# A change to a kernel

A Trainium2 kernel in Tile. Each change is traced through the code before it is run; then its result is given, and at the end why.

## The inputs

From the reference program:

~~~python
D_MODEL = 1024
BATCH = 1
SEQ = 512
DEPTH = 1
GM_GROUPS = 4
GM_DIM = 128
GM_WIDTH = GM_GROUPS * GM_DIM
GM_CHUNK = 128
GDN_HEADS = 4
GDN_DK = 128
GDN_DV = 128
GDN_QK_WIDTH = GDN_HEADS * GDN_DK
GDN_V_WIDTH = GDN_HEADS * GDN_DV
GDN_CONV = 4
GDN_CHUNK = 64
D_MIX = GM_WIDTH + GDN_V_WIDTH
IN_SPLITS = (GM_WIDTH, 2 * GM_WIDTH, 2 * GM_WIDTH + GDN_QK_WIDTH, 2 * GM_WIDTH + 2 * GDN_QK_WIDTH, 2 * GM_WIDTH + 2 * GDN_QK_WIDTH + GDN_V_WIDTH, 2 * GM_WIDTH + 2 * GDN_QK_WIDTH + 2 * GDN_V_WIDTH, 2 * GM_WIDTH + 2 * GDN_QK_WIDTH + 2 * GDN_V_WIDTH + GDN_HEADS)
IN_COLS = IN_SPLITS[-1] + GDN_HEADS
N_EXPERTS = 32
TOP_K = 4
D_FF = D_MODEL
SWIGLU_LIMIT = 7.0
SWIGLU_ALPHA = 1.702
MOE_BLOCK = 256
N_MOD = 6
EPS = 1e-6
kernel_name = 'hybrid_gmlp_gdn_moe_adaln'
_drawn_inputs = setup_inputs
def setup_inputs(seed: int = 0) -> dict:
    key = jax.random.key(seed)
    ks = jax.random.split(key, 24)
    L, D = DEPTH, D_MODEL
    def nrm(k, shape, s):
        return s * jax.random.normal(k, shape, jnp.float32)
    return {
        'x': nrm(ks[0], (BATCH, SEQ, D), 1.0),
        'c': nrm(ks[1], (BATCH, D), 1.0),
        'w_ada': nrm(ks[2], (L, D, N_MOD * D), 0.5 * D ** -0.5),
        'b_ada': nrm(ks[3], (L, N_MOD * D), 0.02),
        'norm1_w': 1.0 + nrm(ks[4], (L, D), 0.05),
        'w_in': nrm(ks[5], (L, D, IN_COLS), D ** -0.5),
        'gm_vnorm_w': 1.0 + nrm(ks[6], (L, GM_GROUPS, GM_DIM), 0.05),
        'gm_w_spatial': nrm(ks[7], (L, GM_GROUPS, GM_CHUNK, GM_CHUNK), GM_CHUNK ** -0.5),
        'gm_b_spatial': 1.0 + nrm(ks[8], (L, GM_GROUPS, GM_CHUNK), 0.1),
        'gdn_conv_w': nrm(ks[9], (L, GDN_CONV, 2 * GDN_QK_WIDTH + GDN_V_WIDTH), GDN_CONV ** -0.5),
        'gdn_a_log': jnp.log(jax.random.uniform(ks[10], (L, GDN_HEADS), jnp.float32, 1.0, 16.0)),
        'gdn_dt_bias': jnp.log(jnp.expm1(jax.random.uniform(ks[11], (L, GDN_HEADS), jnp.float32, 1e-3, 1e-1))),
        'gdn_onorm_w': 1.0 + nrm(ks[12], (L, GDN_DV), 0.05),
        'w_out': nrm(ks[13], (L, D_MIX, D), D_MIX ** -0.5),
        'norm2_w': 1.0 + nrm(ks[14], (L, D), 0.05),
        'w_router': nrm(ks[15], (L, D, N_EXPERTS), D ** -0.5),
        'b_router': nrm(ks[16], (L, N_EXPERTS), 0.01),
        'w_gu': nrm(ks[17], (L, N_EXPERTS, D, 2 * D_FF), D ** -0.5),
        'b_gu': nrm(ks[18], (L, N_EXPERTS, 2 * D_FF), 0.02),
        'w_down': nrm(ks[19], (L, N_EXPERTS, D_FF, D), D_FF ** -0.5),
        'b_down': nrm(ks[20], (L, N_EXPERTS, D), 0.02),
        'norm_f_w': 1.0 + nrm(ks[21], (D,), 0.05),
    }
def setup_inputs(seed=0):
    import zlib
    import numpy as np
    out = dict(_drawn_inputs(seed))
    spreads = {}
    factors = {'norm1_w': 2.702,
     'gm_vnorm_w': 6.891,
     'gm_b_spatial': 2.859,
     'gdn_dt_bias': 3.218,
     'gdn_onorm_w': 5.553,
     'b_router': 36.959,
     'b_gu': 47.136,
     'b_down': 56.497,
     'norm2_w': 6.921}
    for name, (base, spread) in spreads.items():
        noise = np.random.default_rng([zlib.crc32(name.encode()), seed]).standard_normal(out[name].shape)
        drawn = base * np.exp(spread * noise) if base else spread * noise
        out[name] = jnp.asarray(drawn.astype(out[name].dtype))
    for name, factor in factors.items():
        out[name] = (out[name] * factor).astype(out[name].dtype)
    return out
~~~

## The kernel

This version passes the check below. Parts that the changes do not touch are left out, as marked.

~~~python
from contextlib import ExitStack
import concourse.bass as bass
import concourse.tile as tile
from concourse import mybir
F32 = mybir.dt.float32
F32R = mybir.dt.float32r
BF16 = mybir.dt.bfloat16
I32 = mybir.dt.int32
U32 = mybir.dt.uint32
AF = mybir.ActivationFunctionType
OP = mybir.AluOpType
AX = mybir.AxisListType
PSUM = bass.MemoryType.PSUM
DRAM = bass.MemoryType.DRAM
P = 128
SEQ = 512
D = 1024
KC = D // P
NT = SEQ // P
NE = 32
TOPK = 4
EPS = 1e-6
NEG = -1e30
COL_U, COL_GV, COL_Q, COL_K, COL_V, COL_Z, COL_AB = 0, 512, 1024, 1536, 2048, 2560, 3072
N_CHUNK = 8
CH = 64
CAP = 512
UNIT = 64
N_RING = 13
N_W = 4
N_STAGE = 2
N_MS = 3
N_EARLY = 8
SPLIT_BUFS = 3
POOL_EVERY = 1000
def row_bcast(src, offset, n, parts=P):
    return bass.AP(tensor=src.tensor, offset=src.offset + offset, ap=[[0, parts], [1, n]])
def hybrid_block(tc, x, c, w_ada, b_ada, norm1_w, w_in, gm_vnorm_w, gm_w_spatial, gm_b_spatial,
# ... lines 39 to 41 left out
    V, S, G, T = nc.vector, nc.scalar, nc.gpsimd, nc.tensor
    top = ExitStack()
    const = top.enter_context(tc.tile_pool(name="const", bufs=1, side="left"))
    r0 = top.enter_context(tc.tile_pool(name="r0", bufs=1, side="left"))
    ry = ExitStack()
    yp = ry.enter_context(tc.tile_pool(name="yp", bufs=1, side="right"))
    pps = ExitStack()
    psB = pps.enter_context(tc.tile_pool(name="psB", bufs=8, space=PSUM))
    def show(name, t):
        if dbg is not None and name in dbg:
            nc.gpsimd.dma_start(dbg[name], t)
    def mm(o, l, r, start=True, stop=True):
        T.matmul(o, l, r, start=start, stop=stop, skip_group_check=True)
    def bank(shape=None):
        return psB.tile(shape or [P, 512], F32, name="bank", tag="bank")
    def rsqrt(dst, src, pool):
        shp = [P, src.free_size()]
        a = pool.tile(shp, F32, name=f"rs{shp[1]}", bufs=2)
        y = pool.tile(shp, F32, name=f"ry{shp[1]}", bufs=2)
        V.tensor_scalar(a.bitcast(I32), src.bitcast(I32), 1, None, op0=OP.logical_shift_right)
        V.tensor_scalar(y.bitcast(I32), a.bitcast(I32), -1.0, 1597463007.0, op0=OP.mult, op1=OP.add)
        for i in range(3):
            V.scalar_tensor_tensor(a, y, -0.5, y, op0=OP.mult, op1=OP.mult)
            V.tensor_tensor(a, a, src, op=OP.mult)
            V.scalar_tensor_tensor(dst if i == 2 else y, a, 1.5, y, op0=OP.add, op1=OP.mult)
    pro = ExitStack()
    pp = pro.enter_context(tc.tile_pool(name="pro", bufs=1, side="right", reuse_waits="tile"))
    pre = ExitStack()
    pq = pre.enter_context(tc.tile_pool(name="pre", bufs=1, side="right"))
    vt = pq.tile([125, P], F32, name="vt")
# ... lines 72 to 78 left out
    xts = [pq.tile([P, D], F32, name=f"x{t}") for t in range(NT)]
# ... lines 80 to 82 left out
    def load_ada1(half):
        for k in range(KC):
            w = pq.tile([P, 2, 512], F32, name="ada1", bufs=12)
            nc.sync.dma_start(w, w_ada[0, k * P:(k + 1) * P, 0:2048].rearrange(
                "p (s h c) -> p s h c", s=2, h=2)[:, :, half, :])
            ada1[half, k] = w
    load_ada1(0)
    jp = pp.tile([P, P], I32, name="jp")
    G.iota(jp, pattern=[[1, P]], base=0, channel_multiplier=-1)
    ident = const.tile([P, P], F32, name="ident")
    V.tensor_scalar(ident, jp, 0.0, None, op0=OP.is_equal)
    ones = pp.tile([P, P], F32, name="ones")
# ... lines 95 to 98 left out
    cols = const.tile([P, 125], F32, name="cols")
    V.tensor_copy(cols, cols_ps)
    c_act = const.tile([P, KC], F32, name="c_act")
    S.activation(c_act, cols[:, 0:8], AF.Silu)
    n1c, n2c, onc, bac = cols[:, 8:16], cols[:, 16:24], cols[:, 72:73], cols[:, 73:121]
    def convc(j, blk):
        return cols[:, 24 + j * 12 + blk:25 + j * 12 + blk]
    def load_half(src, i, mul=None):
        nk = src.shape[0] // P // 2
        w = pp.tile([P, 1024], F32, name="w", bufs=N_STAGE)
        w3 = w.rearrange("p (k c) -> p k c", k=nk)
        nc.sync.dma_start(w3, src[i * nk * P:(i + 1) * nk * P, :].rearrange("(k p) c -> p k c", p=P))
        if mul is not None:
            G.tensor_tensor(w3, w3, mul, op=OP.mult)
        hi = pp.tile([P, 1024], F32R, name="whi", bufs=N_W)
        lo = pp.tile([P, 1024], F32R, name="wlo", bufs=N_W)
        S.activation(hi, w, AF.Copy)
        G.tensor_tensor(lo, w, hi.bitcast(F32), op=OP.subtract)
        return hi.rearrange("p (k c) -> p k c", k=nk), lo.rearrange("p (k c) -> p k c", k=nk)
    def w_cols(c0):
        return w_in[0, :, c0:c0 + 256]
    def w_mix(part, f):
        return w_out[0, part * 512:(part + 1) * 512, f * 512:(f + 1) * 512]
# ... lines 122 to 128 left out
    def ahead(n):
        while len(ready) < min(n_used[0] + n, len(order)):
            src, i = order[len(ready)]
            f = len(ready) - n_in
            g1f = (f // 2) % 2
            ready.append(load_half(src, i, g1row[:, None, g1f * 512:(g1f + 1) * 512].to_broadcast([P, 2, 512])
                                   if f >= 0 else None))
    def take():
        ahead(3)
        n_used[0] += 1
        return ready[n_used[0] - 1]
    def proj_half(ps, w, i, j):
        hi, lo = w
        js = slice(j * P, (j + 1) * P)
        n = 0
        for a, b in ((hi, hhi), (lo, hhi), (hi, hlo)):
            for k in range(4):
                mm(ps, a[:, k, js], b[:, i * 4 + k, :], start=i == 0 and n == 0, stop=i == 1 and n == 11)
                n += 1
    hT = r0.tile([P, KC, SEQ], F32, name="hT", tag="f16")
    ss = pq.tile([P, NT], F32, name="ss")
    sq = pq.tile([P, D], F32, name="sq")
# ... lines 151 to 163 left out
    sel2 = const.tile([P, 2], F32, name="sel2")
    V.tensor_tensor(sel2[:, 0:1], ident[:, 0:1], ident[:, 32:33], op=OP.add)
    V.tensor_tensor(sel2[:, 1:2], ident[:, 64:65], ident[:, 96:97], op=OP.add)
    g1row = pp.tile([P, D], F32, name="g1row")
    g2f = r0.tile([P, D], F32, name="g2f")
    sh1 = const.tile([P, KC], F32, name="sh1")
    s1 = const.tile([P, KC], F32, name="s1")
    hhi = yp.tile([P, KC, SEQ], F32R, name="hhi", tag="hi16")
    hlo = yp.tile([P, KC, SEQ], F32R, name="hlo", tag="lo16")
    def modulate(half):
# ... lines 174 to 179 left out
        mrs = pq.tile([P, 512], F32, name="mrs")
# ... lines 181 to 206 left out
    gd = gds.enter_context(tc.tile_pool(name="gd", bufs=1, side="right", reuse_waits="tile"))
    ivs = ExitStack()
    iv = ivs.enter_context(tc.tile_pool(name="iv", bufs=1, side="right", reuse_waits="tile"))
    jp64 = gd.tile([P, CH], I32, name="jp64")
    V.tensor_copy(jp64[0:64, :], jp[0:64, 0:64])
    V.tensor_copy(jp64[64:128, :], jp[64:128, 64:128])
    tri64 = gd.tile([P, CH], F32, name="tri64")
    V.tensor_scalar(tri64, jp64, 0.0, None, op0=OP.is_ge)
    strict64 = gd.tile([P, CH], F32, name="strict64")
    V.tensor_scalar(strict64, jp64, 0.0, None, op0=OP.is_gt)
    id64 = gd.tile([P, CH], F32, name="id64")
    V.tensor_scalar(id64, jp64, 0.0, None, op0=OP.is_equal)
    mneg = gd.tile([P, CH], BF16, name="mneg")
    V.tensor_scalar(mneg, jp64, 0.0, NEG, op0=OP.is_lt, op1=OP.mult)
    ident_b = gd.tile([P, P], BF16, name="ident_b")
    V.tensor_copy(ident_b, ident)
    bd1 = gd.tile([P, P], F32, name="bd1")
# ... lines 224 to 226 left out
    tribd = gd.tile([P, P], F32, name="tribd")
    V.scalar_tensor_tensor(tribd, jp, 0.0, bd1, op0=OP.is_ge, op1=OP.mult)
    ii = gd.tile([P, 32], I32, name="ii")
    G.iota(ii, pattern=[[1, 32]], base=0, channel_multiplier=0)
    pi = gd.tile([P, 32], I32, name="pi")
    G.iota(pi, pattern=[[0, 32]], base=0, channel_multiplier=1)
    id32 = gd.tile([P, 32], F32, name="id32")
    lvl = gd.tile([P, 5, 32], F32, name="lvl")
    ta = gd.tile([P, 3, 32], I32, name="ta")
    V.tensor_scalar(ta[:, 2, :], pi, 31, None, op0=OP.bitwise_and)
    V.tensor_tensor(id32, ta[:, 2, :], ii, op=OP.is_equal)
    for n in range(5):
# ... lines 239 to 241 left out
        tb = gd.tile([P, 2, 32], F32, name="tb")
# ... lines 243 to 247 left out
    qm = gd.tile([P, 2], F32, name="qm")
# ... lines 249 to 252 left out
    def conv_silu(ps, blk, dst):
        t = gd.tile([P, SEQ], F32, name="cv", tag="cv", bufs=3)
        S.activation(t, ps, AF.Copy, scale=convc(3, blk))
        for j in (2, 1, 0):
            d = 3 - j
            V.scalar_tensor_tensor(t[:, d:SEQ], ps[:, 0:SEQ - d], convc(j, blk), t[:, d:SEQ],
                                   op0=OP.mult, op1=OP.add)
        S.activation(dst, t.rearrange("p (c i) -> p c i", i=CH), AF.Silu)
    def bc_col(a, n):
        return a[:, :, None].to_broadcast([P, a.shape[1], n])
    wab = gd.tile([P, KC, 8], F32, name="wab")
    S.dma_start(wab, w_in[0, :, COL_AB:COL_AB + 8].rearrange("(k p) c -> p k c", p=P))
    wab2 = gd.tile([P, KC, 16], F32R, name="wab2")
    S.activation(wab2[:, :, 0:8], wab, AF.Copy)
    V.tensor_tensor(wab2[:, :, 8:16], wab, wab2[:, :, 0:8].bitcast(F32), op=OP.subtract)
    alog = gd.tile([P, 2], F32, name="alog")
    dtb = gd.tile([P, 2], F32, name="dtb")
# ... lines 270 to 273 left out
    gcol = gd.tile([P, N_CHUNK, 2], F32, name="gcol")
    eg = gd.tile([P, N_CHUNK, 2], F32, name="eg")
    ed = gd.tile([P, N_CHUNK, 2], F32, name="ed")
    egl = gd.tile([P, 2, N_CHUNK, 2], F32, name="egl")
    ga = gd.tile([P, N_CHUNK, 2], F32, name="ga")
    beta = gd.tile([P, N_CHUNK, 2], F32, name="beta")
    gaf = ga.rearrange("p c h -> p (c h)")
    edf = ed.rearrange("p c h -> p (c h)")
    def gates():
        si = gd.tile([16, 2, 2, 2], I32, name="si")
        G.iota(si, pattern=[[1, 2], [4, 2], [2, 2]], base=0, channel_multiplier=0)
        sp = gd.tile([16, 8], I32, name="sp")
        G.iota(sp, pattern=[[0, 8]], base=0, channel_multiplier=1)
        V.tensor_scalar(sp, sp, 7, None, op0=OP.bitwise_and)
        sab = gd.tile([16, 2, 4], F32, name="sab")
# ... lines 289 to 294 left out
        abT = gd.tile([16, SEQ], F32, name="abT", tag="cv", bufs=3)
        V.tensor_copy(abT, ab_ps)
        yield
        abh = bank([P, N_CHUNK, 2, 2])
        for ch in range(N_CHUNK):
# ... lines 300 to 303 left out
        sm = gd.tile([P, 8, 16], F32, name="sm")
        def tmp(i):
            return sm[:, i, :].rearrange("p (c h) -> p c h", h=2)
# ... lines 307 to 319 left out
        nega = gd.tile([P, 2], F32, name="nega")
# ... lines 321 to 327 left out
        show("beta", beta)
        yield
        gp = bank([P, 4, 16])
        mm(gp[:, 0, :], tribd, gaf)
# ... lines 332 to 340 left out
    wsl = gd.tile([P, 4, P], F32, name="wsl", tag="cv", bufs=3)
    S.dma_start(wsl, gm_w_spatial[0].rearrange("g t s -> t g s"))
    wsT = gd.tile([P, 4, P], F32, name="wsT")
    trif = gd.tile([P, P], F32, name="trif")
    V.tensor_scalar(trif, jp, 0.0, None, op0=OP.is_ge)
    bsp = gd.tile([P, 4, P], F32, name="bsp")
    S.dma_start(bsp.rearrange("p a b -> p (a b)"), row_bcast(gm_b_spatial, 0, 512))
    sh2 = const.tile([P, KC], F32, name="sh2")
    s2 = const.tile([P, KC], F32, name="s2")
    S.dma_start(g1row, row_bcast(b_ada, 2 * D, D))
    S.dma_start(g2f, row_bcast(b_ada, 5 * D, D))
    adaw = r0.tile([P, 4, D], F32, name="adaw", tag="f16")
    def ada_rest():
# ... lines 354 to 356 left out
        def load():
            if steps and free:
                part, k = steps.pop(0)
                b = free.pop(0)
                nc.sync.dma_start(adaw[:, b, :], w_ada[0, k * P:(k + 1) * P, part * D:(part + 1) * D])
                buf[part, k] = b
        for part in range(2, 6):
            if part in (3,):
                mrow = bank()
                for k in range(0, KC, 2):
                    while free and steps:
                        load()
                    for q in range(2):
# ... lines 370 to 374 left out
                        free.append(buf[part, k + q])
                    yield
                mrs = gd.tile([P, 512], F32, name="mrs2", tag="cv", bufs=3)
                S.activation(mrs, mrow, AF.Copy)
# ... lines 379 to 383 left out
                if part == 4:
                    V.scalar_tensor_tensor(s2, s2, 1.0, n2c, op0=OP.add, op1=OP.mult)
                yield
                continue
            for k in range(KC):
                while free and steps:
                    load()
                b = buf[part, k]
                w = adaw[:, b, :]
                if k == 0:
                    acc, ab_ = w, b
                    S.activation(acc, acc, AF.Copy, scale=c_act[:, 0:1])
                else:
                    if k in (2,5):
                        S.activation(w, w, AF.Copy, scale=c_act[:, k:k + 1])
                        G.tensor_tensor(acc, acc, w, op=OP.add)
                    else:
                        V.scalar_tensor_tensor(acc, w, c_act[:, k:k + 1], acc, op0=OP.mult, op1=OP.add)
                    free.append(b)
                yield
            if part == 2:
                for half in range(2):
                    fs = slice(half * 512, (half + 1) * 512)
                    ps = bank()
                    mm(ps, ones, acc[:, fs])
                    V.tensor_tensor(g1row[:, fs], g1row[:, fs], ps, op=OP.add)
            elif part == 5:
                for half in range(2):
                    fs = slice(half * 512, (half + 1) * 512)
                    ps = bank()
                    mm(ps, ones, acc[:, fs])
                    V.tensor_tensor(g2f[:, fs], g2f[:, fs], ps, op=OP.add)
            else:
                ps = bank([P, KC])
                for i in range(KC):
                    mm(ps[:, i:i + 1], acc[:, i * P:(i + 1) * P], one_col)
                dst = sh2 if part == 3 else s2
                V.tensor_tensor(dst, ps, bac[:, part * 8:part * 8 + 8], op=OP.add)
                if part == 4:
                    V.scalar_tensor_tensor(s2, s2, 1.0, n2c, op0=OP.add, op1=OP.mult)
            free.append(ab_)
            yield
    background = ada_rest()
    def rep(m, n):
        return m[:, None, :].to_broadcast([P, n, m.shape[1]])
    kT = gd.tile([P, N_CHUNK, 2, 2, CH], F32, name="kT", tag="kz")
    qT = gd.tile([P, N_CHUNK, 2, 2, CH], F32, name="qT")
    vT = gd.tile([P, N_CHUNK, 2, 2, CH], F32, name="vT", tag="vo")
    def proj(use):
        ps = [bank() for _ in range(2)]
        for i in range(2):
            w = take()
            for j in range(2):
                proj_half(ps[j], w, i, j)
                if i:
                    late.append(lambda j=j: use(j, ps[j]))
                yield
    def conv_to(dst, hp, base):
        return lambda hb, ps: conv_silu(ps, base + hp * 2 + hb, dst[:, :, hp, hb, :])
    def first_fill():
        yield from proj(conv_to(qT, 1, 0))
        for hp in range(2):
            yield from proj(conv_to(vT, hp, 8))
    fill_from = [first_fill()]
    late = []
    n_back = 2
    def fill(n):
        for i in range(n):
            if fill_from:
                done = late[:]
                late.clear()
                if next(fill_from[0], fill_from) is fill_from:
                    fill_from.pop(0)
                for f in done:
                    f()
            for _ in range(n_back):
                next(background, None)
    man = tc.manual_schedule(engines={mybir.EngineType.SP})
    man.__enter__()
    gate_steps = gates()
    next(gate_steps)
    for f in range(3):
        w = take()
        for hb in range(2):
            proj_half(fps[f * 2 + hb], w, 1, hb)
            for g in late:
                g()
            late.clear()
            use = conv_to(*((kT, f, 4) if f < 2 else (qT, 0, 0)))
            late.append(lambda use=use, hb=hb, ps=fps[f * 2 + hb]: use(hb, ps))
            next(background, None)
            if f == 0 and hb == 0:
                next(gate_steps)
    next(gate_steps, None)
    fill(1)
    pw = bank([P, 4, P])
    for g in range(4):
        T.transpose(pw[:, g, :], wsl[:, g, :], ident)
    V.tensor_tensor(wsT, pw, rep(trif, 4), op=OP.mult)
    NC2 = N_CHUNK * 2
    gcf, egf = gcol.rearrange("p c h -> p (c h)"), eg.rearrange("p c h -> p (c h)")
    bef = beta.rearrange("p c h -> p (c h)")
    gt = iv.tile([P, NC2, CH], F32, name="gt", tag="gt")
    dec = gd.tile([P, NC2, CH], F32, name="dec")
    decs = iv.tile([P, NC2, CH], F32, name="decs", tag="xf")
    V.tensor_tensor(gt, bc_col(gaf, CH), rep(tri64, NC2), op=OP.mult)
    for g in range(2):
        gs = slice(g * 8, g * 8 + 8)
        gr = bank([P, 8, CH])
        mm(gr, ident_b, rep(mneg, 8), start=True, stop=False)
        mm(gr, bd1, gt[:, gs, :], start=False, stop=True)
        V.tensor_tensor(dec[:, gs, :], gr, bc_col(gcf[:, gs], CH), op=OP.subtract)
        S.activation(dec[:, gs, :], dec[:, gs, :], AF.Exp)
        G.tensor_tensor(decs[:, gs, :], dec[:, gs, :], rep(strict64, 8), op=OP.mult)
    ssk = gd.tile([P, 2, NC2], F32, name="ssk")
    nrm = gd.tile([P, 7, NC2], F32, name="nrm")
    rk, rq, rki, b2, brk, kd, bkd = (nrm[:, i, :] for i in range(7))
    mt = iv.tile([P, NC2, CH], F32, name="mt", tag="mt")
    scr = iv.tile([P, NC2, CH], F32, name="scr", tag="gt")
    for g in range(2):
        gs = slice(g * 8, g * 8 + 8)
        kk = bank([P, 8, CH])
        for c8 in range(8):
            ch, hp = divmod(g * 8 + c8, 2)
            for hb in range(2):
                mm(kk[hb * 64:hb * 64 + 64, c8, :], kT[:, ch, hp, hb, :], kT[:, ch, hp, hb, :])
        V.tensor_tensor(scr[:, gs, :], kk, rep(id64, 8), op=OP.mult)
        V.tensor_tensor(mt[:, gs, :], kk, decs[:, gs, :], op=OP.mult)
    V.tensor_reduce(ssk[:, 0, :], scr, axis=AX.X, op=OP.add)
    V.tensor_scalar(ssk[:, 0, :], ssk[:, 0, :], EPS, None, op0=OP.add)
    fill(1)
    rsqrt(rk, ssk[:, 0, :], gd)
    V.tensor_tensor(brk, bef, rk, op=OP.mult)
    V.tensor_tensor(b2, brk, rk, op=OP.mult)
    V.tensor_tensor(mt, mt, bc_col(b2, CH), op=OP.mult)
    V.tensor_tensor(rki, ssk[:, 0, :], rk, op=OP.mult)
    V.tensor_tensor(kd, edf, rk, op=OP.mult)
    V.tensor_tensor(bkd, brk, kd, op=OP.mult)
    fill(1)
    md = iv.tile([P, NC2, 32], F32, name="md")
    xtd = iv.tile([P, NC2, 32], F32, name="xtd")
    xd = iv.tile([P, NC2, 32], F32, name="xd")
    w1 = iv.tile([P, NC2, 32], F32, name="w1")
# ... lines 527 to 531 left out
    for n in range(4):
        ms.append(iv.tile([P, NC2, 32], F32, name="ms", bufs=N_MS))
        G.tensor_tensor(ms[n], md, rep(lvl[:, n + 1, :], NC2), op=OP.mult)
    def turn(gs):
        V.transpose(xd[:, gs, :].rearrange("p c i -> p (c i)"), xtd[:, gs, :].rearrange("p c i -> p (c i)"))
# ... lines 537 to 577 left out
    xf = iv.tile([P, NC2, CH], F32, name="xf", tag="xf")
# ... lines 579 to 584 left out
    xfe = iv.tile([P, NC2, CH], F32, name="xfe", tag="gt")
    xfv = gd.tile([P, NC2, CH], F32, name="xfv")
    V.tensor_tensor(xfe, xf, bc_col(egf, CH), op=OP.mult)
    V.tensor_tensor(xfv, xf, bc_col(rki, CH), op=OP.mult)
    while fill_from:
        fill(1)
    qkt = gd.tile([P, NC2, CH], F32, name="qkt")
    scr = iv.tile([P, NC2, CH], F32, name="scr2", tag="mt")
# ... lines 593 to 607 left out
    ktk = gd.tile([P, NC2, P], F32, name="ktk")
    vtk = gd.tile([P, NC2, P], F32, name="vtk")
# ... lines 610 to 616 left out
    nz = gd.tile([P, 2, NC2, CH], F32, name="nz", tag="kz")
# ... lines 618 to 625 left out
    xp = top.enter_context(tc.tile_pool(name="xp", bufs=1, side="left", reuse_waits="tile"))
    x2 = [xp.tile([P, D], F32, name=f"x2_{t}", tag=f"x2_{t}") for t in range(NT)]
    for t in range(NT):
        S.dma_start(x2[t], x[0, t * P:(t + 1) * P, :])
    b3 = xp.tile([96, 3 * D], BF16, name="b3")
    sel_i = gd.tile([96, 96], BF16, name="sel_i")
    V.tensor_copy(sel_i, ident[0:96, 0:96])
    sel = xp.tile([96, NE], BF16, name="sel")
    V.tensor_tensor(sel, sel_i[:, 0:32], sel_i[:, 32:64], op=OP.add)
    V.tensor_tensor(sel, sel, sel_i[:, 64:96], op=OP.add)
    def bias_parts():
        for q in range(6):
            src = b_down[0, :, (q - 4) * 512:(q - 3) * 512] if q > 3 else b_gu[0, :, q * 512:(q + 1) * 512]
            bf = gd.tile([96, 512], F32, name="bf", tag="cv", bufs=3)
            bo = b3[:, q * 512:(q + 1) * 512]
            for r in range(3):
                S.dma_start(bf[r * 32:r * 32 + 32, :], src)
            yield
            V.tensor_copy(bo, bf)
            V.tensor_tensor(bf[0:64], bf[0:64], bo[0:64], op=OP.subtract)
            V.tensor_copy(bo[0:64], bf[0:64])
            yield
            V.tensor_tensor(bf[0:32], bf[0:32], bo[0:32], op=OP.subtract)
            V.tensor_copy(bo[0:32], bf[0:32])
            yield
    for _ in background:
        pass
    yy = r0.tile([P, KC, SEQ], F32, name="yy", tag="f16")
    ya, yb = yy[:, 0:4], yy[:, 4:8]
    yhi = yp.tile([P, KC, SEQ], F32R, name="yhi", tag="hi16")
    ylo = yp.tile([P, KC, SEQ], F32R, name="ylo", tag="lo16")
    def split_y(k):
        S.activation(yhi[:, k, :], yy[:, k, :], AF.Copy)
        V.tensor_tensor(ylo[:, k, :], yy[:, k, :], yhi[:, k, :].bitcast(F32), op=OP.subtract)
    def split_yt(t):
        ts = slice(t * P, (t + 1) * P)
        S.activation(yhi[:, 4:8, ts], yb[:, :, ts], AF.Copy)
        V.tensor_tensor(ylo[:, 4:8, ts], yb[:, :, ts], yhi[:, 4:8, ts].bitcast(F32), op=OP.subtract)
    def gelu_times(half):
        def use(j, ps):
            k = half * 2 + j
            u = gd.tile([P, SEQ], F32, name="gu", tag="cv", bufs=3)
            S.activation(u, ps, AF.Gelu)
            V.tensor_tensor(ya[:, k, :], ya[:, k, :], u, op=OP.mult)
            split_y(k)
        return use
    def silu_to(half):
        return lambda j, ps: S.activation(yb[:, half * 2 + j, :], ps, AF.Silu)
    def gate_value(half, then):
        pgs = [bank([P, 2, 256]) for _ in range(2)]
        for i in range(2):
            hi, lo = take()
            for t in range(NT):
                n = 0
                for a, b in ((hhi, hi), (hhi, lo), (hlo, hi)):
                    for k in range(4):
                        mm(pgs[t // 2][:, t % 2, :], a[:, i * 4 + k, t * P:(t + 1) * P], b[:, k, :],
                           start=i == 0 and n == 0 and t % 2 == 0, stop=i == 1 and n == 11)
                        n += 1
                if t % 2:
                    yield
        def norm():
            for tp in range(2):
                gv = gd.tile([P, 2, 2, P], F32, name="gv", bufs=2)
                S.activation(gv.rearrange("p t a b -> p t (a b)"), pgs[tp], AF.Gelu)
                gsq = gd.tile([P, 4, P], F32, name="gsq")
                gss = gd.tile([P, 4], F32, name="gss", bufs=2)
                gvf = gv.rearrange("p t a b -> p (t a) b")
                V.tensor_tensor(gsq, gvf, gvf, op=OP.mult)
                V.tensor_reduce(gss, gsq, axis=AX.X, op=OP.add)
                V.tensor_scalar(gss, gss, 1.0 / P, EPS, op0=OP.mult, op1=OP.add)
                rsqrt(gss, gss, gd)
                V.tensor_tensor(gvf, gvf, bc_col(gss, P), op=OP.mult)
                then.append((half, tp * 2 * P, gv))
        late.append(norm)
    def gate_mix(half, t0, gv):
        pz = bank([P, 2, 2, P])
        for t in range(2):
            for j in range(2):
                mm(pz[:, j, t, :], gv[:, t, j, :], wsT[:, half * 2 + j, :])
        for j in range(2):
            g = half * 2 + j
            V.scalar_tensor_tensor(ya[:, g, t0:t0 + 2 * P].rearrange("p (t s) -> p t s", t=2), pz[:, j],
                                   cols[:, 121 + g:122 + g], rep(bsp[:, g, :], 2), op0=OP.mult, op1=OP.add)
    def out_mm(part, w, f, t):
        ts, fs = slice(t * P, (t + 1) * P), slice(f * 512, f * 512 + 512)
        ps = bank()
        n = 0
        for i, (hi, lo) in enumerate(w):
            for a, b in ((yhi, hi), (ylo, hi), (yhi, lo)):
                for k in range(2):
                    mm(ps, a[:, part * 4 + i * 2 + k, ts], b[:, k, :], start=n == 0, stop=n == 11)
                    n += 1
        return lambda: V.tensor_tensor(x2[t][:, fs], x2[t][:, fs], ps, op=OP.add)
    def second_fill():
        for half in range(2):
            yield from proj(silu_to(half))
        then = []
        yield from gate_value(0, then)
        for steps in (gate_value(1, then), proj(gelu_times(0))):
            n = 0
            for _ in steps:
                yield
                n += 1
                if n in (2, 3):
                    gate_mix(*then.pop(0))
        yield from proj(gelu_times(1))
        yield
        for f in range(2):
            w = [take(), take()]
            for t in range(NT):
                late.append(out_mm(0, w, f, t))
                yield
    fill_from.append(second_fill())
    background = bias_parts()
    n_back = 1
    st = gd.tile([P, 2, 2, P], F32, name="st")
    oo = gd.tile([P, NC2, P], F32, name="oo", tag="vo")
    sso = gd.tile([P, NC2], F32, name="sso")
    rows = [slice(0, 64), slice(64, 128)]
    pairs = [(hb, hp) for hb in range(2) for hp in range(2)]
    on = gd.tile([P, 2, NC2], F32, name="on")
    V.tensor_scalar(on[:, 0, :], rq, float(P) ** -0.5, None, op0=OP.mult)
    V.tensor_tensor(on[:, 1, :], on[:, 0, :], on[:, 0, :], op=OP.mult)
    def out_norm(t):
        gs = slice(t * 4, t * 4 + 4)
        on0, on1 = on[:, 0, gs], on[:, 1, gs]
        V.tensor_tensor(on1, on1, sso[:, gs], op=OP.mult)
        V.tensor_scalar(on1, on1, 1.0 / P, EPS, op0=OP.mult, op1=OP.add)
        rsqrt(on1, on1, gd)
        V.tensor_tensor(on0, on0, on1, op=OP.mult)
        V.tensor_tensor(oo[:, gs, :], oo[:, gs, :], bc_col(on0, P), op=OP.mult)
        def turn():
            pt = bank([P, 2, 4, CH])
            for c4 in range(4):
                T.transpose(pt.rearrange("p a b i -> p (a b i)")[:, c4 * P:(c4 + 1) * P], oo[:, t * 4 + c4, :], ident)
            for c in range(2):
                t0 = (t * 2 + c) * CH
                V.scalar_tensor_tensor(yb[:, :, t0:t0 + CH], pt[:, c], onc, yb[:, :, t0:t0 + CH],
                                       op0=OP.mult, op1=OP.mult)
        return turn
    for ch in range(N_CHUNK):
        c2 = slice(ch * 2, ch * 2 + 2)
        pv = bank([P, 2, P])
        po = bank([P, 2, 2, P])
        vk = gd.tile([P, 2, P], F32, name="vk", bufs=2)
        vn = gd.tile([P, 2, P], F32, name="vn", bufs=2)
        for hb, hp in pairs:
            mm(pv[rows[hb], hp, :], xfv[rows[hb], ch * 2 + hp, :], vtk[rows[hb], ch * 2 + hp, :],
               start=hp == 0, stop=ch == 0)
        if ch:
            for hb, hp in pairs:
                mm(pv[rows[hb], hp, :], nz[:, hb, ch * 2 + hp, :], st[:, hb, hp, :], start=False, stop=True)
        V.tensor_tensor(vk, pv, bc_col(bkd[:, c2], P), op=OP.mult)
        fill(1)
        if ch:
            for hb, hp in pairs:
                mm(po[rows[hb], 0, hp, :], qT[:, ch, hp, hb, :], st[:, hb, hp, :])
        V.tensor_tensor(vn, pv, bc_col(brk[:, c2], P), op=OP.mult)
        if ch < N_CHUNK - 1:
            for hb in range(2):
                ps = bank([P, 2, P])
                for hp in range(2):
                    mm(ps[:, hp, :], ktk[rows[hb], ch * 2 + hp, :], vk[rows[hb], hp, :])
                if ch:
                    for hp in range(2):
                        V.scalar_tensor_tensor(st[:, hb, hp, :], st[:, hb, hp, :], egl[:, hb, ch, hp:hp + 1],
                                               ps[:, hp, :], op0=OP.mult, op1=OP.add)
                else:
                    V.tensor_copy(st[:, hb], ps)
        fill(2)
# ... lines 797 to 804 left out
        for hp in range(2):
            osq = gd.tile([P, P], F32, name="osq", bufs=2)
            S.activation(osq, oo[:, ch * 2 + hp, :], AF.Square, accum_out=sso[:, ch * 2 + hp:ch * 2 + hp + 1])
        fill(1)
        if ch % 2:
            turn_o = out_norm(ch // 2)
            if ch < N_CHUNK - 1:
                late.append(turn_o)
        if ch == N_CHUNK - 2:
            split_yt(0)
            split_yt(1)
    while fill_from:
        fill(1)
    for f in late:
        f()
    for _ in background:
# ... lines 821 to 830 left out
    xhi = r0.tile([P, NT, D], F32R, name="xhi", tag="f16")
    xlo = [None] * NT
    inv = xp.tile([P, NT], F32, name="inv")
    posm = xp.tile([P, NT, NE], F32, name="posm")
    wts = xp.tile([P, NT, TOPK], F32, name="wts")
    slots = xp.tile([P, NT, TOPK], I32, name="slots")
    cnt = xp.tile([1, NE], I32, name="cnt")
    offs = xp.tile([1, NE], I32, name="offs")
    cls = xp.tile([1, NE], I32, name="cls")
    clsf = xp.tile([1, NE], F32, name="clsf")
    cntf = xp.tile([NE, NE], F32, name="cntf")
    strict32 = xp.tile([NE, NE], F32, name="strict32")
    eids = xp.tile([1, NE], I32, name="eids")
    ixf = xp.tile([P, NT, TOPK], F32, name="ixf")
    moe = ExitStack()
    moe_sb = ExitStack()
    wpa = moe_sb.enter_context(tc.tile_pool(name="wpa", bufs=1, side="left", reuse_waits="tile"))
    ring = [wpa.tile([P, 2048], F32, name=f"ring{i}") for i in range(N_EARLY)]
    ids = {0: 0}
    def load_chunk(i):
        p, j = divmod(i, 12)
        if p >= n_exp:
            return
        t = ring[i % N_RING]
        e = bass.ds(ids[p], 1) if p else slice(0, 1)
        if j < KC:
            nc.sync.dma_start(t, w_gu[0, e, j * P:(j + 1) * P, :].rearrange("e p c -> (e p) c"))
        else:
            j -= KC
            nc.sync.dma_start(t.rearrange("p (k c) -> p k c", k=2),
                              w_down[0, e, j * 256:(j + 1) * 256, :].rearrange("e (k p) c -> p (e k) c", p=P))
    op = ExitStack()
    ow = op.enter_context(tc.tile_pool(name="ow", bufs=1, side="left", reuse_waits="tile"))
    iota_i = ow.tile([P, P], I32, name="iota_i")
    G.iota(iota_i, pattern=[[1, P]], base=0, channel_multiplier=0)
    iota = xp.tile([P, P], F32, name="iota")
    V.tensor_copy(iota, iota_i)
    iota32 = iota[:, 0:NE]
    strict_b = ow.tile([P, P], BF16, name="strict_b")
    V.tensor_scalar(strict_b, jp, 0.0, None, op0=OP.is_gt)
    V.tensor_scalar(strict32, jp[0:NE, 0:NE], 0.0, None, op0=OP.is_gt)
    ones_b = ow.tile([P, P], BF16, name="ones_b")
    V.memset(ones_b, 1.0)
    mb = ow.tile([P, NT, NE], BF16, name="mb")
    wr = ow.tile([P, KC, NE], F32, name="wr")
    S.dma_start(wr, w_router[0].rearrange("(k p) e -> p k e", p=P))
    wr2 = ow.tile([P, KC, NE], F32, name="wr2")
    V.tensor_tensor(wr2, wr, s2[:, :, None].to_broadcast([P, KC, NE]), op=OP.mult)
    lb = ow.tile([P, NE], F32, name="lb")
# ... lines 880 to 887 left out
    def norm2(t):
        xt = ow.tile([P, D], F32, name="xt", bufs=2)
        ss = ow.tile([P, 2], F32, name="ss2", bufs=2)
        S.activation(xt, x2[t], AF.Square, accum_out=ss[:, 0:1])
        V.tensor_scalar(ss[:, 0:1], ss[:, 0:1], 1.0 / D, EPS, op0=OP.mult, op1=OP.add)
        rsqrt(ss[:, 1:2], ss[:, 0:1], ow)
        V.tensor_scalar(xt, x2[t], ss[:, 1:2], None, op0=OP.mult)
        V.tensor_tensor(inv[:, t:t + 1], ss[:, 0:1], ss[:, 1:2], op=OP.mult)
        xns.append(xt)
    def parts(t):
        S.activation(xhi[:, t, :], xns[t], AF.Copy)
        xlo[t] = xp.tile([P, D], F32R, name=f"xlo{t}", tag=f"x2_{t}")
        G.tensor_tensor(xlo[t], xns[t], xhi[:, t, :].bitcast(F32), op=OP.subtract)
    def logits(t):
        xnT = ow.tile([P, KC, P], F32, name="xnT", bufs=2)
# ... lines 903 to 911 left out
        lg = ow.tile([P, NE], F32, name="lg", bufs=2)
# ... lines 913 to 915 left out
        mx = ow.tile([P, 8], F32, name="mx", bufs=4)
        ix = ow.tile([P, 8], U32, name="ix", bufs=2)
# ... lines 918 to 920 left out
        m = ow.tile([P, NE], F32, name="m", bufs=4)
# ... lines 922 to 926 left out
    def places(t, m):
        for u in range(t):
            mm(pos_ps[:, t, :], ones_b, mb[:, u, :], start=u == 0, stop=False)
        mm(pos_ps[:, t, :], strict_b, mb[:, t, :], start=t == 0, stop=True)
        V.scalar_tensor_tensor(posm[:, t, :], pos_ps[:, t, :], 1.0, m, op0=OP.add, op1=OP.mult)
        V.tensor_scalar(posm[:, t, :], posm[:, t, :], -1.0, None, op0=OP.add)
    def weights(t, mx):
        nm = ow.tile([P, 8], F32, name="nm", bufs=2)
        V.tensor_scalar(nm[:, 0:1], mx[:, 0:1], -1.0, None, op0=OP.mult)
        S.activation(nm[:, 4:8], mx[:, 0:4], AF.Exp, bias=nm[:, 0:1], accum_out=nm[:, 1:2])
        V.reciprocal(nm[:, 2:3], nm[:, 1:2])
        V.tensor_scalar(wts[:, t, :], nm[:, 4:8], nm[:, 2:3], None, op0=OP.mult)
# ... lines 939 to 941 left out
    def route(t):
        routed.append(logits(t))
        parts(t)
        if t:
            places(t - 1, routed[t - 1][1])
    for t in range(NT):
# ... lines 948 to 951 left out
        if t == NT - 1:
            pro.close()
            ry.close()
            wpb = moe_sb.enter_context(tc.tile_pool(name="wpb", bufs=1, side="right", reuse_waits="tile"))
            ring += [wpb.tile([P, 2048], F32, name=f"ring{i}") for i in range(N_EARLY, N_RING)]
# ... lines 957 to 974 left out
    if dbg is not None and "x2" in dbg:
        for t in range(NT):
            xd_ = ow.tile([P, D], F32, name="xd_")
# ... lines 978 to 987 left out
    mp = moe_sb.enter_context(tc.tile_pool(name="mp", bufs=2, side="right", reuse_waits="tile"))
    psT2 = moe.enter_context(tc.tile_pool(name="psT2", bufs=2, space=PSUM))
    psG = moe.enter_context(tc.tile_pool(name="psG", bufs=6, space=PSUM))
    dp = moe.enter_context(tc.tile_pool(name="dp", bufs=1, space=DRAM))
    n_rows = SEQ * TOPK
    y_rows = dp.tile([n_rows + CAP, D], F32, name="y_rows")
    def row_slice(row, n):
        return slice(row, row + n) if isinstance(row, int) else bass.ds(row, n)
    def gather(pcol, n, h):
        pm = mp.tile([P, NT, P], F32R, name="pm", tag="ati", bufs=1)[:, :, 0:n]
        for t in range(NT):
            V.tensor_scalar(pm[:, t, :], iota[:, 0:n], pcol[:, t:t + 1], None, op0=OP.is_equal)
        xg = mp.tile([P, 2, 512], F32, name="xg", tag="sg", bufs=1)[0:n]
        for b in range(2):
            gp_ = psT2.tile([P, 512], F32, name="t")[0:n]
# ... lines 1003 to 1006 left out
        def finish(b):
            tp = psT2.tile([P, 4, P], F32, name="t")[:, :, 0:n]
            for j in range(4):
                T.transpose(tp[:, j], xg[:, b, j * P:(j + 1) * P], ident[0:n, 0:n])
            cs = slice(b * 4, b * 4 + 4)
            V.tensor_tensor(h[:, cs], tp, s2[:, cs, None].to_broadcast([P, 4, n]), op=OP.mult)
            V.tensor_tensor(h[:, cs], h[:, cs], sh2[:, cs, None].to_broadcast([P, 4, n]), op=OP.add)
        return finish
    n_split = [0]
    def split_w(w):
        hi = mp.tile([P, 512], F32R, name="whi", bufs=SPLIT_BUFS)
        lo = mp.tile([P, 512], F32R, name="wlo", bufs=SPLIT_BUFS)
        S.activation(hi, w, AF.Copy)
        n_split[0] += 1
        (V if n_split[0] % POOL_EVERY else G).tensor_tensor(lo, w, hi.bitcast(F32), op=OP.subtract)
        return hi, lo
    def swiglu(sums, w, small=False):
        n = sums[0][0].shape[0]
        g, u, sg = ((mp.tile([P, 256], F32, name=nm + "x", bufs=1) if small else
                     mp.tile([P, D], F32, name=nm, bufs=1))[0:n] for nm in ("gate", "up", "sg"))
        for i, (gate, up) in enumerate(sums):
            g_, u_, s_ = (a[:, i * w:i * w + w] for a in (g, u, sg))
            V.tensor_scalar(g_, gate, 7.0, None, op0=OP.min)
            S.activation(s_, g_, AF.Sigmoid, scale=1.702)
            V.tensor_scalar(u_, up, 7.0, -7.0, op0=OP.min, op1=OP.max)
            V.tensor_tensor(g_, g_, s_, op=OP.mult)
            V.scalar_tensor_tensor(u_, u_, 1.0, g_, op0=OP.add, op1=OP.mult)
        return u
    class Unit:
        def __init__(self, e, n, first, h, row):
            self.e, self.n, self.h, self.first = e, n, h, first
            self.small = first > 0 and n == 32
            self.row = row + first if first else row
            self.ng, self.w = P // n, D * n // P
            self.lsel = sel[:, e:e + 1].to_broadcast([96, n])
        def gu_start(self):
            n, w = self.n, self.w
            ps = [psG.tile([P, 512], F32, name="gu") for _ in range(2 if n == 64 else 1)]
            if n == 64:
                self.gate, self.up = ps[0], ps[1]
            else:
                self.gate, self.up = ps[0][:, 0:w], ps[0][:, w:2 * w]
            self.both = None if n == 64 else ps[0].rearrange("p (i c) -> p i c", i=2)
            self.gu_mm(self.lsel, b3[:, 0:2 * D], True, False)
        def gu_mm(self, l, src, start, stop):
            n, w = self.n, self.w
            if self.both is not None:
                v = src.rearrange("p (i c) -> p i c", i=2)
                for b in range(self.ng):
                    mm(self.both[b * n:b * n + n], l, v[:, :, b * w:b * w + w], start=start, stop=stop)
                return
            for i, o in ((0, self.gate), (1, self.up)):
                for b in range(self.ng):
                    mm(o[b * n:b * n + n, :], l, src[:, i * D + b * w:i * D + b * w + w], start=start, stop=stop)
        def gu_chunk(self, k, wt):
            self.gu_mm(self.h[:, k, :], wt, False, k == KC - 1)
        def act(self):
            self.a = swiglu([(self.gate, self.up)], self.w, self.small)
        def turn(self):
            nj = self.w // P
            t = psG.tile([P, 4, P], F32, name="gu")[:, 0:nj]
            for j in range(nj):
                T.transpose(t[:, j, :], self.a[:, j * P:(j + 1) * P], ident)
            self.at = mp.tile([P, 4, P], F32, name="at", tag="hx", bufs=1)[:, 0:nj]
            S.activation(self.at, t, AF.Copy)
        def down_mm(self, l, src, start, stop):
            n, w = self.n, self.w
            for b in range(self.ng):
                mm(self.dn[b * n:b * n + n, :], l, src[:, b * w:b * w + w], start=start, stop=stop)
        def down_start(self):
            self.dn = psG.tile([P, 512], F32, name="gu")[:, 0:self.w]
            self.down_mm(self.lsel, b3[:, 2 * D:3 * D], True, False)
        def down_chunk(self, f, src):
            n, nj = self.n, self.w // P
            b, j = divmod(f, nj)
            self.down_mm(self.at[:, j, b * n:b * n + n], src, False, f == KC - 1)
        def store(self):
            yo = (mp.tile([P, 256], F32, name="yx", tag="sgx", bufs=1) if self.small else
                  mp.tile([P, D], F32, name="yo", bufs=1))[:, 0:self.w]
            for b in range(self.ng):
                bs = slice(b * self.n, b * self.n + self.n)
                V.tensor_tensor(yo[bs], self.dn[bs], g2f[bs, b * self.w:b * self.w + self.w], op=OP.mult)
            nc.sync.dma_start(y_rows[row_slice(self.row, self.n), :].rearrange("s (b d) -> b s d", b=self.ng), yo)
    class Wide:
        small = False
        def __init__(self, e, n, h, row):
            self.e, self.n, self.h, self.row = e, n, h, row
            self.lsel = sel[:, e:e + 1].to_broadcast([96, n])
        def gu_start(self):
            self.gu = [psG.tile([P, 512], F32, name="gu")[0:self.n] for _ in range(4)]
            for c in range(4):
                mm(self.gu[c], self.lsel, b3[:, c * 512:(c + 1) * 512], True, False)
        def gu_chunk(self, k, wt):
            hh, hl = self.h[k]
            for c in range(4):
                hi, lo = split_w(wt[:, c * 512:(c + 1) * 512])
                for a, b in ((hh, hi), (hl, hi), (hh, lo)):
                    mm(self.gu[c], a, b, False, k == KC - 1 and b is lo)
        def act(self):
            self.a = swiglu([(self.gu[c], self.gu[2 + c]) for c in range(2)], 512)
        def turn(self):
            n = self.n
            self.at = mp.tile([P, KC, P], F32R, name="ati", bufs=1)[:, :, 0:n]
            self.al = mp.tile([P, KC, P], F32R, name="atl", bufs=1)[:, :, 0:n]
            for c in range(2):
                t = psG.tile([P, 4, P], F32, name="gu")[:, :, 0:n]
                for j in range(4):
                    T.transpose(t[:, j, :], self.a[:, (c * 4 + j) * P:(c * 4 + j + 1) * P], ident[0:n, 0:n])
                cs = slice(c * 4, c * 4 + 4)
                S.activation(self.at[:, cs, :], t, AF.Copy)
                V.tensor_tensor(self.al[:, cs, :], t, self.at[:, cs, :].bitcast(F32), op=OP.subtract)
        def down_start(self):
            self.dn = [psG.tile([P, 512], F32, name="gu")[0:self.n] for _ in range(2)]
            for c in range(2):
                mm(self.dn[c], self.lsel, b3[:, 2 * D + c * 512:2 * D + (c + 1) * 512], True, False)
        def down_chunk(self, f, src):
            for c in range(2):
                hi, lo = split_w(src[:, c * 512:(c + 1) * 512])
                for a, b in ((self.at, hi), (self.al, hi), (self.at, lo)):
                    mm(self.dn[c], a[:, f, :], b, False, f == KC - 1 and b is lo)
        def store(self):
            yo = mp.tile([P, D], F32, name="yo", bufs=1)[0:self.n]
            for c in range(2):
                cs = slice(c * 512, (c + 1) * 512)
                V.tensor_tensor(yo[:, cs], self.dn[c], g2f[0:self.n, cs], op=OP.mult)
            nc.sync.dma_start(y_rows[row_slice(self.row, self.n), :], yo)
    E_ = mybir.EngineType
    engines = [E_.PE, E_.Activation, E_.DVE, E_.SP, E_.Pool]
    h_next = mp.tile([P, KC, P], F32, name="hn", bufs=1)
    h_hi = mp.tile([P, KC, P], F32R, name="hhi", bufs=1)
    h_lo = mp.tile([P, KC, P], F32R, name="hlo", bufs=1)
    def shifted(e, first):
        pc = mp.tile([P, NT], F32, name="pc")
        V.tensor_scalar(pc, posm[:, :, e], float(-first), None, op0=OP.add)
        return pc
# ... lines 1142 to 1178 left out
    def gather_into(e):
        if e >= n_exp:
            return None
        return gather(posm[:, :, e], P, h_next)
    def split_h(e):
        if e >= n_exp:
            return
        for c in range(2):
            cs = slice(c * 4, c * 4 + 4)
            S.activation(h_hi[:, cs], h_next[:, cs], AF.Copy)
            V.tensor_tensor(h_lo[:, cs], h_next[:, cs], h_hi[:, cs].bitcast(F32), op=OP.subtract)
    def more(e, n, first):
        h = mp.tile([P, KC, 64], F32, name="hx", bufs=1)[:, :, 0:n]
        finish = gather(shifted(e, first), n, h)
        for b in range(2):
            finish(b)
        return Unit(e, n, first, h, rows[e])
    oz = mp.tile([NE, 170], F32, name="oz", bufs=1)
# ... lines 1197 to 1214 left out
    def order_rows():
        o = psT2.tile([P, 512], F32, name="t")
# ... lines 1217 to 1230 left out
    def order_slots():
        pt = psT2.tile([P, 4, P], F32, name="t")[0:NE]
        for t in range(NT):
            T.transpose(pt[:, t, :], posm[:, t, :], ident)
        post = mp.tile([P, 4, P], F32, name="post", tag="sg", bufs=1)[0:NE]
        S.activation(post, pt, AF.Copy)
        o = psT2.tile([P, 512], F32, name="t")
# ... lines 1238 to 1243 left out
        o2 = psT2.tile([P, 512], F32, name="t")
# ... lines 1245 to 1252 left out
    sf = mp.tile([P, NT, TOPK], F32, name="sf", bufs=1)
    junk = mp.tile([P, NE], F32, name="junk", bufs=1)
    rows, kinds = {0: 0}, {}
    def load_id(p):
        if p >= n_exp:
            return
        ids[p] = nc.values_load(eids[0:1, p:p + 1], engines=[E_.SP], min_val=0, max_val=NE - 1,
                                skip_runtime_bounds_check_because="a permutation of the experts")
    def load_kind(p):
        if p >= n_exp:
            return
        kinds[p] = nc.values_load(cls[0:1, p:p + 1], engines=engines, min_val=0, max_val=5,
                                  skip_runtime_bounds_check_because="five comparisons summed")
    def load_row(p):
        if p >= n_exp:
            return
        rows[p] = nc.values_load(offs[0:1, p:p + 1], engines=[E_.SP], min_val=0, max_val=n_rows,
                                 skip_runtime_bounds_check_because="sums of counts that sum to 2048")
# ... lines 1271 to 1280 left out
    def after_act(e):
        if e == 0:
            order_slots()
        return gather_into(e + 1)
# ... lines 1285 to 1308 left out
    fp = top.enter_context(tc.tile_pool(name="fp", bufs=2, side="right"))
    nf = fp.tile([P, D], F32, name="nf", bufs=1)
    S.dma_start(nf, row_bcast(norm_f_w, 0, D))
    for t in range(NT):
        a = fp.tile([P, D], F32, name="xa")
        V.tensor_tensor(a, xhi[:, t, :].bitcast(F32), xlo[t].bitcast(F32), op=OP.add)
        V.tensor_scalar(a, a, inv[:, t:t + 1], None, op0=OP.mult)
        for k in range(TOPK):
            yt = fp.tile([P, D], F32, name="yt", bufs=4)
# ... lines 1318 to 1320 left out
        ss = fp.tile([P, 1], F32, name="ssf")
        sq = fp.tile([P, D], F32, name="sqf", bufs=1)
# ... lines 1323 to 1329 left out
_INS = ['x', 'c', 'w_ada', 'b_ada', 'norm1_w', 'w_in', 'gm_vnorm_w', 'gm_w_spatial', 'gm_b_spatial',
        'gdn_conv_w', 'gdn_a_log', 'gdn_dt_bias', 'gdn_onorm_w', 'w_out', 'norm2_w', 'w_router',
        'b_router', 'w_gu', 'b_gu', 'w_down', 'b_down', 'norm_f_w']
_OUTS = [((1, 512, 1024), 'float32')]
def kernel(**inputs):
# ... lines 1335 to 1339 left out
    for name in _INS:
        a = _np.ascontiguousarray(inputs[name])
        arrays[f"in_{name}_dram"] = a
        args.append(nc.dram_tensor(f"in_{name}_dram", a.shape, mybir.dt.from_np(a.dtype),
                                   kind="ExternalInput").ap())
    for i, (shape, dtype) in enumerate(_OUTS):
        args.append(nc.dram_tensor(f"out_{i}_dram", shape, mybir.dt.from_np(_np.dtype(dtype)),
# ... lines 1347 to 1352 left out
~~~

## The check

Each version is built for the chip and then run in the instruction-level simulator with its race detector on. The run must end, and the outputs must be finite and agree with the reference within bounds. A version can fail by a data race, a semaphore race, a deadlock, NaN or inf, wrong values, a read of memory that it has not written, or a refusal by the build. The simulator fills memory that was never written with NaN and refuses most reads of bytes that still belong to an earlier tile. Tile gives a tile its slot at its first write; tiles of one tag take their slots in the order in which the code first writes them, while other ready work may be reordered; a deadlock over slots is found when the kernel is built.

## Change 1, to the kernel above

~~~diff
--- before.py
+++ after.py
@@ -447,6 +447,11 @@
     fill_from = [first_fill()]
     late = []
     n_back = 2
+    def flush():
+        done = late[:]
+        late.clear()
+        for f in done:
+            f()
     def fill(n):
         for i in range(n):
             if fill_from:
@@ -730,7 +735,7 @@
                 if n in (2, 3):
                     gate_mix(*then.pop(0))
         yield from proj(gelu_times(1))
-        yield
+        flush()
         for f in range(2):
             w = [take(), take()]
             for t in range(NT):
~~~

### Trace

1. The diff, hunk by hunk.
- Hunk 1 adds `flush()`, which copies `late`, clears it and calls each closure. It adds no tile, bank or semaphore.
- Hunk 2 replaces the `yield` after `yield from proj(gelu_times(1))` in `second_fill` by `flush()`. It touches the trace order of the closures in `late`, tiles `ya`, `yhi`, `ylo`, tags `cv`, `bank`, `w`, `whi`, `wlo`, and the step count of the generator.

2. How `fill` runs a step. It does `done = late[:]`, `late.clear()`, `next(fill_from[0], ...)`, then `for f in done: f()`. A closure queued in call n is traced in call n+1, after that call's generator step.

3. Old order at the tail of `proj(gelu_times(1))`. For `i=1`, `proj` appends `use(j, ps[j])` and yields.
- Call A (i=1, j=0) queues use0.
- Call B (j=1) has done=[use0], queues use1, then traces use0.
- Call C has done=[use1, turn_o], `turn_o` being queued by the `ch` loop after call B. The step reaches the bare `yield`, then use1 is traced.
- Call D traces `take(), take()` and `out_mm(0, w, 0, 0)`, after use1.

4. New order. Calls A and B are unchanged. Call C takes done=[use1, turn_o] and clears `late` before resuming the generator. Does `flush()` run use1? The name `late` is bound once in the printed lines, `late = []`, and both functions share that list. Inside call C it is empty, since use1 sits in the local `done` of `fill`. `flush()` traces nothing, on any alignment with the `ch` loop, because every resume is preceded by `late.clear()`. The generator goes on to `w = [take(), take()]` and `late.append(out_mm(0, w, f, t))` with f=0, t=0, and yields. Only then is use1 called.

5. What `out_mm(0, w, 0, 0)` reads. Its matmuls are traced at once; only the add into `x2[t]` is deferred. The stationary operand is `a[:, part * 4 + i * 2 + k, ts]` with part=0, so i=0 reads blocks 0 and 1, i=1 reads blocks 2 and 3, at columns 0:128, for `a` in `yhi`, `ylo`, `yhi`.

6. Who writes those blocks. `gelu_times(half)` sets `k = half * 2 + j` and ends in `split_y(k)`, which writes `yhi[:, k, :]` and `ylo[:, k, :]`.
- Blocks 0 and 1 come from `gelu_times(0)`, traced several calls earlier.
- Block 2 comes from use0, traced in call B.
- Block 3 comes from use1, now traced after these matmuls.
- `split_yt` writes only `[:, 4:8, ts]`.
No printed line writes `yhi[:, 3, 0:128]` or `ylo[:, 3, 0:128]` before matmuls n=7 (`yhi`), n=9 (`ylo`) and n=11 (`yhi`). Tile derives dependencies from trace order, so `split_y(3)` is ordered after those reads, as a write after a read. The accesses are ordered, which excludes a data race, but the wrong way round.

7. What the bytes hold. `yhi` is `yp.tile(..., tag="hi16")` and `ylo` has `tag="lo16"`, in pool `yp` with `bufs=1`. The same tags belong to `hhi` and `hlo`, of equal shape `[P, KC, SEQ]`. The slot passed to `yhi` at its first write, so block 3 still holds block 3 of `hhi`. These bytes are finite, yet belong to an earlier tile, and the simulator refuses such a read.

8. Does a slot cycle stop the build first?
- The write of block 3 waits on the `out_mm` matmuls. Those wait on `split_y(0..2)`, the weights and a bank, and none of these needs use1 directly.
- Tag `bank` has 8 slots. At call C `ps[1]` stays live until use1's `Gelu`, which needs only the `proj` matmuls and a `cv` slot. One `out_mm` bank is added beside it and the loop's `pv`, `po` and `ps`, roughly five or six of eight.
- In `whi`/`wlo` (`N_W = 4`) the two `take()` calls follow all `proj` matmuls in both versions, so slot release is unchanged.
- In tag `cv` the first write of `u` keeps its place relative to `bias_parts`, which advances after the `done` loop.
No cycle appears in the printed lines. Lines 797 to 804 of the `ch` loop are left out.

9. Remaining trips. For f=0, t=1..3 and for f=1, `out_mm` is traced after use1 and reads valid blocks. The generator is one step shorter; `while fill_from: fill(1)` and `for f in late: f()` drain whatever remains. Only columns 0:512 of `x2[0]` would be spoiled. No engine, dtype or operand form changes.

10. Weighing. The read of block 3 of `yhi` and `ylo` ahead of `split_y(3)` follows from trace order alone and occurs on every schedule. It should be met at matmul n=7 of the first `out_mm`, as a read of bytes left by `hhi`. Wrong values in tokens 0 to 127 would come only later, at the comparison. A build deadlock is not indicated. The version is expected to fail on the stale read.

Verdict before the run: it reads memory that it has not written, or goes out of bounds (chance of passing: 3 in 100).

### Result

The version read memory that it had not written, or went out of bounds.

~~~text
RuntimeError: Attempt to read data for sbuf tensor yhi_1991 (id: 181) accessed memory that's potentially conflicting with
  - hhi_197 (line 171, 
~~~

## Trying a fix

Step 4 found the empty `flush()`, and steps 6 and 7 the stale block: the message's `yhi_1991` is the reader and `hhi_197` (line 171) the earlier tile; its text is cut there. A repair must let `flush()` reach the closures that `fill` took before resuming the generator.

~~~diff
--- before.py
+++ after.py
@@ -448,7 +448,8 @@
     late = []
     n_back = 2
+    held = []
     def flush():
-        done = late[:]
-        late.clear()
+        done = held[:]
+        held.clear()
         for f in done:
             f()
@@ -456,10 +457,9 @@
         for i in range(n):
             if fill_from:
-                done = late[:]
+                held.extend(late)
                 late.clear()
                 if next(fill_from[0], fill_from) is fill_from:
                     fill_from.pop(0)
-                for f in done:
-                    f()
+                flush()
             for _ in range(n_back):
                 next(background, None)
~~~

The generator's `flush()` now traces the last `gelu_times(1)` closure, with `split_y(3)`, before `take()` and `out_mm(0, w, 0, 0)`. The later `flush()` in `fill` finds `held` empty, so nothing runs twice; other steps keep their order. No tile is added, and `ps[1]` is evacuated before the new bank. The removed step shifts `out_mm` against the `ch` loop, leaving a small risk of a slot cycle around the left-out lines. Chance of passing: 91 in 100.

The patched version passed the check.

The pass confirms that the `flush()` in `second_fill` now reaches the pending closure; the patched version was not run on a chip. The patch cures the fault: `split_y(3)` is traced before the first `out_mm`, the dropped `yield` stays dropped, and no extra wait is written. The run also met no slot cycle from the shorter generator, left-out lines included. The two hunks work together and neither was tested alone. The words "A repair must" above are too strict: putting the `yield` back would restore the passing kernel's order as well. The printed code shows no other place to mend.

## Why change 1 failed

The rule is Tile's: it derives dependencies from the order in which instructions are traced, so a read traced before its write is never made to wait for it. In the passing kernel the bare `yield` returned control to `fill`, which traced the pending closure before the generator reached `out_mm`.

A chip would be harmed too (not run): the order is fixed in the program, so the matmuls would multiply blocks left by `hhi` and `hlo`, spoiling `x2[0][:, 0:512]`.

The trace in hindsight. Steps 4, 6 and 7 decided it, and the message bears them out. Step 8 rested on a guess, "roughly five or six of eight" banks, and on left-out lines of the `ch` loop; the result settles that doubt for the failing version, since the kernel built and ran up to the refused read. The message, as far as it is printed, names neither the matmul nor the block, so n=7 stays a reading of the code. The matching stale read of `ylo` at n=9 was not reported, and the patched version removes it as well.

To carry over. When a `yield` that delays tracing is replaced by a call that drains a queue of deferred closures, check which list holds the pending closure at the moment the generator resumes. Then check that each block of a tile is written under that tile's name before its first traced read, whether the tag is reused or not.
